# A change to a kernel

A Trainium2 kernel in raw Bass. Each change is traced through the code before it is run; then its result is given, and at the end why.

## The inputs

From the reference program:

~~~python
D_MODEL = 1024
BATCH = 1
SEQ = 256
DEPTH = 2
HEAD_DIM = 64
MIX_WIDTH = D_MODEL
FOX_HEADS = MIX_WIDTH // (4 * HEAD_DIM)
MOBA_HEADS = MIX_WIDTH // (4 * HEAD_DIM)
RWKV_HEADS = MIX_WIDTH // (2 * HEAD_DIM)
FOX_WIDTH = FOX_HEADS * HEAD_DIM
MOBA_WIDTH = MOBA_HEADS * HEAD_DIM
RWKV_WIDTH = RWKV_HEADS * HEAD_DIM
RWKV_DECAY_LORA = 64
RWKV_ICLR_LORA = 64
RWKV_GATE_LORA = 160
RWKV_GN_EPS = 64e-5
FOX_IN = 3 * FOX_WIDTH + FOX_HEADS
MOBA_IN = 3 * MOBA_WIDTH
RWKV_IN = 3 * RWKV_WIDTH + RWKV_DECAY_LORA + RWKV_ICLR_LORA + RWKV_GATE_LORA
IN_WIDTH = FOX_IN + MOBA_IN + RWKV_IN
FOX_QBLOCK = 128
MOBA_BLOCK = 256
MOBA_TOPK = 3
MOBA_QCHUNK = 32
ROPE_THETA = 500000.0
ROPE_DIM = HEAD_DIM // 4
FFN_DIM = 2816
MEM_LEN = 256
XATTN_HEADS = 4
XATTN_HEAD_DIM = 128
XATTN_WIDTH = XATTN_HEADS * XATTN_HEAD_DIM
NORM_EPS = 1e-6
CONV_WIDTH = 512
CONV_KSIZE = 3
ATTN_HEADS = 8
ATTN_WIDTH = ATTN_HEADS * HEAD_DIM
IDX_HEADS = 8
IDX_DIM = 64
INDEX_TOPK = 256
Q_BLOCK = 128
def setup_inputs(seed=0):
    out = dict(first_inputs(seed))
    for name, value in second_inputs(seed + 1).items():
        if name != "x":
            out[name + "_2"] = value
    return out
def setup_inputs(seed=0):
    import zlib
    import numpy as np
    out = dict(_drawn_inputs(seed))
    spreads = {}
    factors = {'ffn1_norm': 2.978,
     'fox_q_gain': 8.0,
     'fox_k_gain': 8.0,
     'moba_q_gain': 8.0,
     'moba_k_gain': 8.0,
     'rwkv_k_k': 4.614,
     'rwkv_ln_w': 4.202,
     'rwkv_ln_b': 3.519,
     'xattn_norm': 8.0,
     'xattn_mem_norm': 8.0,
     'xattn_q_gain': 8.0,
     'xattn_k_gain': 8.0,
     'ffn2_norm': 3.615,
     'q_norm_g_2': 29.268,
     'k_norm_g_2': 32.713,
     'norm_g_2': 2.811,
     'pool_scale_2': 8.0}
    for name, (base, spread) in spreads.items():
        noise = np.random.default_rng([zlib.crc32(name.encode()), seed]).standard_normal(out[name].shape)
        drawn = base * np.exp(spread * noise) if base else spread * noise
        out[name] = __import__('jax').numpy.asarray(drawn.astype(out[name].dtype))
    for name, factor in factors.items():
        out[name] = (out[name] * factor).astype(out[name].dtype)
    return out
~~~

## The kernel

This version passes the check below. Parts that the changes do not touch are left out, as marked.

~~~python
import numpy as np
import concourse.bass as bass
from concourse import mybir
F32 = mybir.dt.float32
F32R = mybir.dt.float32r
BF16 = mybir.dt.bfloat16
I32 = mybir.dt.int32
ACT = mybir.ActivationFunctionType
ALU = mybir.AluOpType
AX = mybir.AxisListType.X
P = 128
S = 256
NT = S // P
# ... lines 14 to 18 left out
ZR = 1824
HD = 64
# ... lines 21 to 28 left out
STREAM = UNITS + RING
assert UNITS1 % RING == 0 and UNITS2 % RING == 0
EPS = 1e-6
GN_EPS = 64e-5
NEG = -1e30
TAKEN = -3e38
ZQ, ZK, ZV, ZF, ZN = ZR, ZR + 512, ZR + 1024, ZR + 1536, ZR + 1540
PC = {n: 512 * i for i, n in enumerate(["q", "k", "v", "iq", "ik"])}
PC["iw"] = PC["ik"] + 64
# ... lines 38 to 44 stand in the diff
R_FB = ZR + 512 * 9
R_N = R_FB + 4
PW_NORM, PW_CONV, PW_N = 0, 8, 20
Q_GQ, Q_GK, Q_PS, Q_N = 0, 512, 1024, 1536
def constants():
    s = np.arange(P)[:, None]
    t = np.arange(P)[None, :]
    same = (s // 64) == (t // 64)
    c = {}
    c["ident"] = (s == t)
# ... lines 55 to 67 stand in the diff
    for g, w in enumerate((2, 4, 8, 16)):
        for q in range(S):
            lo = max(0, q - w + 1)
            band[g, lo:q + 1, q] = 1.0 / min(q + 1, w)
        band[g] -= np.eye(S)
    c["band"] = band.reshape(4, NT, P, S).transpose(2, 0, 1, 3).reshape(P, -1)
    inv = (500000.0 ** (-np.arange(0, 16, 2) / 16.0)).astype(np.float32)
    c["inv"] = np.repeat(inv[None, :], P, 0)
    inv2 = np.float32(1.0) / (10000.0 ** (np.arange(0, 64, 2) / 64.0)).astype(np.float32)
    ang = (np.arange(S, dtype=np.float32)[:, None] * inv2[None, :]).astype(np.float32).astype(np.float64)
# ... lines 78 to 88 left out
class Token:
    def __init__(self, sem, val):
        self.sem, self.val = sem, val
class Engine:
# ... lines 93 to 95 left out
    def wait(self, *toks):
        for t in toks:
            if t is None:
                continue
            if isinstance(t, (list, tuple)):
                self.wait(*t)
            elif not isinstance(t.val, int):
                self.e.wait_ge(t.sem, t.val)
            elif self.seen.get(id(t.sem), 0) < t.val:
                self.seen[id(t.sem)] = t.val
                self.e.wait_ge(t.sem, t.val)
    def done(self, ins):
        self.n += 1
        ins.then_inc(self.sem, 1)
        return Token(self.sem, self.n)
class Program:
# ... lines 112 to 117 left out
        self.last_v = None
# ... lines 119 to 136 left out
        self.SM = sb("small", [P, 512], F32)
# ... lines 138 to 140 left out
        self.PS = nc.alloc_psum_tensor("ps", [P, 8 * 512], F32)
# ... lines 142 to 146 left out
    def V(self, method, *args, after=(), **kw):
        self.dve.wait(self.last_v, *after)
        self.last_v = self.dve.done(method(*args, **kw))
        return self.last_v
    def A(self, out, in_, func, after=(), **kw):
        self.act.wait(*after)
        return self.act.done(self.act.e.activation(out, in_, func, **kw))
    def bank(self, b, n=512, nb=1):
        return self.PS[:, b * 512:b * 512 + (n if nb == 1 else nb * 512)]
    def mem(self, *shape):
        n = int(np.prod(shape))
        v = self.arena[:, self.top:self.top + n]
        self.top += n
        assert self.top <= self.arena_n, (self.top, self.arena_n)
        if len(shape) == 1:
            return v
        names = "abcd"[:len(shape)]
        return v.rearrange(f"p ({' '.join(names)}) -> p {' '.join(names)}", **dict(zip(names, shape)))
    def c(self, name):
        o, n = COFF[name]
        return self.C[:, o:o + n]
    def event(self, name, val):
        return Token(self.ev[name], val)
    def split_next(self):
# ... lines 171 to 173 left out
        use = self.scope_use + m // RING
        self.act.e.wait_ge(self.s_load[i], use * 16 + 16)
        self.act.e.wait_ge(self.s_mm, n + 1)
        self.act.e.activation(self.whi[i][:, :, :], self.raw[i][:, :, :], ACT.Copy).then_inc(self.s_hi, 1)
        self.dve.e.wait_ge(self.s_hi, n + 1)
        self.dve.e.tensor_tensor(self.wlo[i][:, :, :], self.raw[i][:, :, :], self.whi[i][:, :, :].bitcast(F32),
                                 ALU.subtract).then_inc(self.s_lo, 1)
    def products(self, jobs, ahi, alo, after=()):
# ... lines 182 to 205 left out
    def gemm_steps(self, banks, nk, kt0=0, width=512, toks=None, after=(), first=True):
# ... lines 207 to 213 left out
    def rstd(self, out, ss, n, eps, tok):
        self.dve.wait(tok)
        t = self.dve.done(self.dve.e.tensor_scalar(out, ss, 1.0 / n, eps, ALU.mult, ALU.add))
        return self.power(out, t)
# ... lines 218 to 221 left out
    def turn(self, cols, banks, gain=None, kt0=0, ready=None):
        toks, left = [None] * kt0, {}
        for k, src in enumerate(cols):
            b = banks[k % len(banks)]
            self.pe.wait(ready[k] if isinstance(ready, list) else ready, left.get(b))
# ... lines 227 to 243 left out
    def norm_turn(self, src, gain, banks, halves, slot=0, junk=None):
        toks = self.turn([[src[:, t, k * P:(k + 1) * P] for t in range(NT)] for k in range(8)], banks, gain,
                         ready=[halves[k // 4] for k in range(8)])
        rs, ss = (self.SM[:, o:o + NT] for o in (72 + 4 * slot, 74 + 4 * slot))
# ... lines 248 to 260 left out
    def project(self, nk, toks, after=()):
# ... lines 262 to 266 left out
    def ffn_in(self, j, toks=None):
        after = [] if toks else [self.event("h_ready", 2 * j)]
# ... lines 269 to 275 left out
        for t in range(NT):
# ... lines 277 to 280 left out
            self.dve.e.scalar_tensor_tensor(self.H[:, t, :], self.bank(4 + t)[:, 256:512], self.rs[0][t],
                                            self.SG[:, t, :], ALU.mult, ALU.mult).then_inc(self.ev["h_ready"], 1)
    def ffn_turn(self, j, first=False):
# ... lines 284 to 291 left out
        for kk in range(2):
            self.act.wait(self.event("h_turned", 2 * j + (kk + 1)))
            self.act.e.activation(self.HHI[:, kk, :], self.bank(6 + kk, S), ACT.Copy).then_inc(self.ev["ht_hi"], 1)
            self.dve.wait(self.event("ht_hi", 2 * j + (kk + 1)))
            self.dve.e.tensor_tensor(self.HLO[:, kk, :], self.bank(6 + kk, S), self.HHI[:, kk, :].bitcast(F32),
                                     ALU.subtract).then_inc(self.ev["ht_lo"], 1)
    def ffn_out(self, j):
        toks = []
# ... lines 300 to 316 left out
    def ffn(self, gain, jb, halves):
        toks = self.norm_turn(self.X, gain, [6, 7, 0, 1, 2, 3], halves)
        self.ffn_in(jb, toks)
        self.pe.wait(toks)
        for b in range(4):
            self.pe.e.matmul(self.bank(b), self.zero[:, 0:P], self.zero[:, :], start=True, stop=False,
                             skip_group_check=True)
# ... lines 324 to 331 left out
        toks = self.ffn_out(jb + NJ - 1)
        return [self.add_half(h, [h, 2 + h], 0.5, toks[h]) for h in range(2)]
    def column_group(self, dst, g, col, width, banks, before, toks=(), func=None):
        tok = yield from self.gemm_steps(
            banks, 8, width=width, after=[*toks, self.event("z_act", before + 2), self.event("z_dve", before + 2)])
        cols = slice(col, col + width) if isinstance(col, int) else bass.ds(col, width)
        self.act.wait(tok)
        self.act.e.activation(dst[:, 0, cols], self.bank(banks[0], width), func or ACT.Copy,
                              scale=self.rs[0][0]).then_inc(self.ev["z_act"], 1)
        if func is None:
            self.dve.wait(tok)
            self.dve.e.tensor_scalar(dst[:, 1, cols], self.bank(banks[1], width), self.rs[0][1], None,
                                     ALU.mult).then_inc(self.ev["z_dve"], 1)
        else:
            self.act.e.activation(dst[:, 1, cols], self.bank(banks[1], width), func,
# ... lines 347 to 355 left out
            for u in range(2):
                g = i * 2 + u
                self.drain(self.column_group(dst, g, g * 512, 512, [2 * u, 2 * u + 1], g - 1))
        self.loop(count, 8, body)
        return [self.event("z_act", 2 * count + 2), self.event("z_dve", 2 * count + 2)]
    def weave(self, *threads, pace=(1.0, 1.0)):
        clocks = [[0.0, n, t] for n, t in enumerate(threads)]
        while clocks:
            now = min(clocks, key=lambda c: (c[0], c[1]))
# ... lines 365 to 371 stand in the diff
        e.wait(ready)
        x3 = x.rearrange("p (h d) -> p h d", h=nh)
        t = e.done(e.e.tensor_tensor(tmp, x, x, ALU.mult))
        e.wait(t)
        t = e.done(e.e.tensor_reduce(sm, tmp.rearrange("p (h d) -> p h d", h=nh), AX, ALU.add))
        t = self.rstd(sm, sm, hd, EPS, t)
        yield 1.5 + nh * hd / 500
        e.wait(t)
        t = e.done(e.e.tensor_tensor(x3, x3, sm.unsqueeze(2).to_broadcast([P, nh, hd]), ALU.mult))
# ... lines 381 to 384 left out
    def rope(self, x, nh, half, cos, sin, tmp, ready):
        e = self.dve
        e.wait(ready)
        x1, x2 = x[:, :, 0:half], x[:, :, half:2 * half]
        cb, sb = (a.unsqueeze(1).to_broadcast([P, nh, half]) for a in (cos, sin))
        v = tmp[:, 0:3 * nh * half].rearrange("p (a h d) -> p a h d", a=3, h=nh)
# ... lines 391 to 395 left out
        e.e.tensor_tensor(x1, x1, v[:, 0], ALU.subtract)
        return e.done(e.e.tensor_tensor(x2, v[:, 2], v[:, 1], ALU.add))
    def turn_plain(self, dst, src, n, b, ready, gain=None, free=None, on=None):
        self.pe.wait(ready, free)
        for k in range(n):
            ins = self.pe.e.transpose(self.bank(b)[:, k * P:(k + 1) * P], src[:, k * P:(k + 1) * P], self.c("ident"))
        tp = self.pe.done(ins)
        e = on or self.act
        e.wait(tp)
        v = self.bank(b, n * P).rearrange("p (k c) -> p k c", k=n)
        if e is self.act:
            return e.done(e.e.activation(dst, v, ACT.Copy, scale=gain if gain is not None else 1.0))
        if gain is not None:
            return e.done(e.e.tensor_scalar(dst, v, gain, None, ALU.mult))
        return e.done(e.e.tensor_copy(dst, v))
    def softmax_pv(self, nh, hd, SB, nk, v_of, out, PT, tok, free, banks_t, bank_o, res):
        dve, act, pe = self.dve, self.act, self.pe
        mx, sm = self.SM[:, 32:32 + nh], self.SM[:, 48:48 + nh]
# ... lines 414 to 428 left out
        left, ready = {}, {}
        for g in range(0, len(todo), per):
            b = banks_t[(g // per) % len(banks_t)]
            part = todo[g:g + per]
            pe.wait(te[part[-1][0]], left.get(b), free)
# ... lines 434 to 446 left out
        for h in range(nh):
            for k in range(nkt):
                pe.wait(ready[h, k])
# ... lines 450 to 454 left out
        tp = pe.done(ins)
        dve.wait(tp, tr)
        o3 = self.bank(bank_o, nh * hd).rearrange("p (h d) -> p h d", h=nh)
        self.last_v = dve.done(dve.e.tensor_tensor(out.rearrange("p (h d) -> p h d", h=nh), o3,
                                                   sm.unsqueeze(2).to_broadcast([P, nh, hd]), ALU.mult))
        res[:] = [self.last_v, tp]
        yield 0.8
    def load(self, name, dst, src):
        assert name not in self.loaded
        self.loaded[name] = True
        self.nc.scalar.dma_start(dst, src).then_inc(self.dma[name], 16)
        return Token(self.dma[name], self.layer_no * 16 + (self.dma_base[name] + 16))
    def attention(self, par, rows, t_z, banks):
        Z = self.Z
# ... lines 469 to 471 left out
        QT, KT, SB, PT = self.mem(2, S), self.mem(2, S), self.mem(4, S), self.mem(8 * P)
        for t_ in range(NT):
# ... lines 474 to 477 left out
        tmp = SB.rearrange("p h k -> p (h k)")
# ... lines 479 to 487 left out
        self.V(v.scalar_tensor_tensor, LF, f, 0.0, ab, ALU.min, ALU.subtract, after=[t])
# ... lines 489 to 492 left out
        for t_ in range(NT):
# ... lines 494 to 508 left out
        free = None
        for fox in (True, False):
# ... lines 511 to 525 left out
            for qt in range(NT):
                nk = P * (qt + 1)
                qs = slice(qt * P, (qt + 1) * P)
                pe.wait(tq, t_lf, free, self.last_v)
                for h in range(4):
                    hp, po = h // 2, HD * (h % 2)
                    out = self.bank((even, odd)[h % 2])[:, hp * S:hp * S + nk]
                    ins = pe.e.matmul(out, QT[po:po + HD, hp, qs], KT[po:po + HD, hp, 0:nk], start=True, stop=not fox,
                                      skip_group_check=True)
                    if fox:
                        for st in range(qt + 1):
                            cum = self.c("cum")[:, st * S:(st + 1) * S]
                            pe.e.matmul(out, cum[:, qs], LF[:, st, h:h + 1].to_broadcast([P, nk]), start=False,
                                        stop=False, skip_group_check=True)
                            ins = pe.e.matmul(out, LN[:, st, h:h + 1].to_broadcast([P, P]), cum[:, 0:nk],
                                              start=False, stop=st == qt, skip_group_check=True)
# ... lines 542 to 544 left out
                for g in range(2):
                    ps = self.bank((even, odd)[g]).rearrange("p (s k) -> p s k", s=2)
                    dst = SB[:, g::2, :]
                    mask = self.c("causal").unsqueeze(1).to_broadcast([P, 2, P])
                    t_s = self.V(v.scalar_tensor_tensor, dst[:, :, nk - P:nk], ps[:, :, nk - P:nk], scale, mask,
                                 ALU.mult, ALU.add, after=[tp, free])
                    if qt:
                        t_s = self.V(v.tensor_scalar, dst[:, :, 0:P], ps[:, :, 0:P], scale, None, ALU.mult)
                yield 1
                res = []
                yield from self.softmax_pv(4, HD, SB[:, :, 0:nk], nk,
                                           lambda h, k: Z[:, k, ZV + off + h * HD:ZV + off + (h + 1) * HD],
                                           Z[:, qt, ZQ + off:ZQ + off + 256], PT, t_s, free, [bt, odd], even, res)
                self.t_att, free = res
    def rwkv(self, par, rows, lora, t_z, banks, base):
        Z, act, pe = self.Z, self.act, self.pe
# ... lines 561 to 585 stand in the diff
        t = self.V(v.memset, ZS[0:1, :], 0.0, after=[t_z])
# ... lines 587 to 607 stand in the diff
            pe.wait(ta, t0)
            for i, w in enumerate((128, 128, 32)):
                ins = pe.e.transpose(self.bank(B0)[0:w, i * P:(i + 1) * P], L[:, i * P:i * P + w], self.c("ident"))
            tp = pe.done(ins)
            self.A(LT[:, 0:2, :], self.bank(B0, 256).rearrange("p (k c) -> p k c", k=2), ACT.Copy, after=[tp])
            ta = self.A(LT[0:32, 2, :], self.bank(B0)[0:32, 256:384], ACT.Copy)
            yield 2.5
            pe.wait(ta, lora)
            W = self.LORA
            pe.e.matmul(self.bank(B1), LT[0:64, 0, :], W[0:64, 0, :], start=True, stop=True)
            pe.e.matmul(self.bank(B2), LT[64:128, 0, :], W[64:128, 0, :], start=True, stop=True)
            pe.e.matmul(self.bank(B3), LT[:, 1, :], W[:, 1, :], start=True, stop=False)
            tp = pe.done(pe.e.matmul(self.bank(B3), LT[0:32, 2, :], W[0:32, 2, :], start=False, stop=True))
            yield 3.5
            self.V(v.tensor_tensor, T1, self.bank(B1), rows[:, R_W0:R_W0 + 512], ALU.add, after=[tp])
# ... lines 623 to 629 stand in the diff
            pe.wait(t_ld)
            tp = pe.done(pe.e.matmul(self.bank(B1), self.c("cum64"), T1, start=True, stop=True))
            for hp in range(4):
                ins = pe.e.matmul(self.bank(B2)[:, 2 * hp:2 * hp + 2], T1[:, hp * P:(hp + 1) * P], self.c("ones64"),
                                  start=True, stop=True, skip_group_check=True)
            tw = pe.done(ins)
            t_cx = self.V(v.tensor_tensor, T4, self.bank(B1), T1, ALU.subtract, after=[tp])
            self.A(T2, self.bank(B1), ACT.Exp, after=[tp, t_cx])
            self.A(T3, self.bank(B1), ACT.Exp, scale=-1.0)
# ... lines 639 to 645 stand in the diff
            t = self.power(sm, t)
# ... lines 647 to 656 stand in the diff
            self.V(v.tensor_tensor, T7, T7, T5, ALU.mult)
# ... lines 658 to 755 stand in the diff
                    pe.e.matmul(self.bank(B2)[:, cols], T3[co, cols], U[co, cols], start=True, stop=False,
# ... lines 757 to 788 stand in the diff
        K, VV = self.mem(NT, 512), self.mem(NT, 512)
        MEM = self.arena[:, self.top - 2048:self.top].rearrange("p (t d) -> p t d", t=NT)
        kt = self.KT.rearrange("p h k -> p (h k)")
        self.VV = VV
        act.wait(self.t_att)
        t_mem = self.load("d_mem", MEM, self.a["mem"].rearrange("(t p) d -> p t d", p=P))
        yield 4
        toks = self.norm_turn(MEM, pv[:, PV_MEM:PV_MEM + 8], banks, [t_mem, t_mem], slot=1, junk=kt)
        rs = self.rs[1]
        yield 6
        b = banks[:2]
        tok = yield from self.gemm_steps(b, 8, toks=toks, after=[toks])
        t_k = [self.A(K[:, t, :], self.bank(b[t]), ACT.Copy, after=[tok, self.t_rs[1]], scale=rs[t])
               for t in range(NT)][-1]
        tok = yield from self.gemm_steps(b, 8, after=[t_k])
        self.t_v = [self.A(VV[:, t, :], self.bank(b[t]), ACT.Copy, after=[tok], scale=rs[t]) for t in range(NT)][-1]
        self.t_kt = []
        tmp, sm = self.Z[:, 0, ZK:ZK + 512], self.SM[:, 116:120]
        for t_ in range(NT):
            self.last_v = t = yield from self.head_norm(K[:, t_, :], 4, P, tmp, sm, [t_k, self.last_v])
            yield 1
            self.t_kt.append(self.turn_plain(self.KT[:, :, t_ * P:(t_ + 1) * P], K[:, t_, :], 4, banks[2], t,
                                             gain=pv[:, PV_XK:PV_XK + 1], free=self.t_kt[-1:]))
    def cross_attention(self, halves):
# ... lines 813 to 817 left out
        QT, tmp = self.mem(4, S), self.mem(512)
        SB, PT, O = self.mem(4, S), self.mem(8 * P), self.mem(NT, 512)
        sm = self.SM[:, 0:4]
        toks = self.norm_turn(self.X, pv[:, PV_X:PV_X + 8], [4, 5, 6, 7], halves)
# ... lines 822 to 825 left out
        for t_ in range(NT):
            t = self.drain(self.head_norm(Q[:, t_, :], 4, P, tmp, sm, [t_q[t_], *toks, self.last_v]))
# ... lines 828 to 830 left out
        free = None
        for qt in range(NT):
            pe.wait(tq, self.t_kt, free)
            for h in range(4):
                ins = pe.e.matmul(self.bank(6 + h // 2)[:, (h % 2) * S:(h % 2 + 1) * S],
                                  QT[:, h, qt * P:(qt + 1) * P], self.KT[:, h, :], start=True, stop=True,
                                  skip_group_check=True)
# ... lines 838 to 843 left out
            free = res[1]
        toks = self.turn([[O[:, t, k * P:(k + 1) * P] for t in range(NT)] for k in range(4)], [4, 5, 6, 7],
                         ready=self.last_v)
        self.top = mark
        return self.project(4, toks, after=[self.last_v])
    def block1(self):
        a = self.a
        self.top = 0
        self.XN, self.H, self.SG = self.mem(NT, D), self.mem(NT, 256), self.mem(NT, 256)
        rows, self.LORA, pv, self.Z = self.mem(R_N), self.mem(3, 512), self.mem(48), self.mem(NT, ZN)
        self.PV = pv
        fixed = self.top
        def sources(first):
            return [[self.Z[:, t, first + k * P:first + (k + 1) * P] for t in range(NT)] for k in range(4)]
        def side(par, t_rows, toks, mark):
            widths = [512, 512, ZN - 6 * 512]
            for n, w in enumerate(widths):
                g = 4 + n
                t_z = yield from self.column_group(self.Z, g, 512 * g, w, [0, 1], g)
            yield from self.attention(t_rows, rows, t_z, [0, 1, 2])
            self.top = mark
            yield from self.memory_kv(par, [0, 1, 2])
            self.t_turned = self.turn(sources(ZQ), [2], ready=(self.t_att, self.t_kt))
            yield 3
            yield from self.gemm_steps([0, 1], 4, toks=self.t_turned, after=[self.t_v])
        def layer(l):
            par = self.load("d_par", pv[:, 0:PV_N], a["pv1"][bass.ds(l, 1)].rearrange("a p n -> p (a n)"))
            t_rows = self.load("d_rows", rows, a["rows1"][bass.ds(l, 1)].rearrange("a b n -> (a b) n").to_broadcast(
                [P, R_N]))
            lora = self.load("d_lora", self.LORA, a["lora"][bass.ds(l, 1)].rearrange("a k p n -> p (a k) n"))
            halves = self.ffn(pv[:, PV_FFN1:PV_FFN1 + 8], 0, [par, par])
            toks = self.norm_turn(self.X, pv[:, PV_MIX:PV_MIX + 8], [4, 5, 6, 7], halves)
# ... lines 876 to 882 stand in the diff
            for h in range(2):
                tok = self.gemm([2 * h, 2 * h + 1], 4, kt0=4, toks=toks, first=False)
                halves.append(self.add_half(h, [2 * h, 2 * h + 1], 1.0, tok))
            self.top = fixed
            halves = self.cross_attention(halves)
            self.ffn(pv[:, PV_FFN2:PV_FFN2 + 8], NJ, halves)
        self.layers(UNITS1, layer)
    def layers(self, per, layer):
        base = self.done_units
# ... lines 892 to 895 left out
        with self.nc.Fori(0, DEPTH, engines=self.compute) as l:
            for e in self.engines:
                e.n, e.seen = 0, {}
            self.last_v = None
# ... lines 900 to 911 left out
        self.last_v = None
    def block2(self):
# ... lines 914 to 917 left out
        self.XN = self.mem(NT, D)
        Pm, rows, PW, pv, band = self.mem(NT, PN), self.mem(Q_N), self.mem(4, P), self.mem(24), self.mem(4, NT, S)
# ... lines 920 to 928 left out
        def conv_and_pool(ready, par, t_rows, t_pw, b):
            left = None
            for g2 in range(2):
                pe.wait(ready["pu"], t_band, left)
# ... lines 933 to 941 left out
            for t in range(NT):
                pe.wait(left, t_pw)
# ... lines 944 to 970 left out
        def side(toks, par, t_rows, t_pw):
            silu = {"pg", "cg", "ag"}
            ready = {}
            extras = conv_and_pool(ready, par, t_rows, t_pw, 2)
            names = ["pu", "pg", "cb", "cc", "cx", "cg", "ag"] + ["mg"] * 6
            for n, name in enumerate(names):
                g = 5 + n
                func = ACT.Silu if name in silu else ACT.Sigmoid if name == "mg" else None
                ready[name] = yield from self.column_group(Pm, g, P2 + 512 * n, 512, [0, 1], g, func=func)
                if n:
                    yield next(extras, 0)
            t1 = self.A(self.AHI[:, 0:4, :], CV, ACT.Copy, after=[self.t_conv, *ready["mg"]])
            t1 = self.V(v.tensor_tensor, self.ALO[:, 0:4, :], CV, self.AHI[:, 0:4, :].bitcast(F32), ALU.subtract,
                        after=[t1])
            left = ready["mg"]
            for h in range(2):
                tok = yield from self.gemm_steps([0, 1], 4, toks=[t1] * 4, after=[left])
                left = self.merge(merged, col, 0, h, [0, 1], tok)
                yield 0
            toks = self.turn([[col(t, "pu")[:, k * P:(k + 1) * P] for t in range(NT)] for k in range(4)],
                             [2], kt0=4, ready=(self.t_pool, self.t_branch))
            yield 3
            for h in range(2):
                tok = yield from self.gemm_steps([0, 1], 4, kt0=4, toks=toks, after=[left])
                left = self.merge(merged, col, 2, h, [0, 1], tok)
            self.t_side = left
        def layer(l):
            par = self.load("d_par", pv[:, 0:PW_N], a["pv2"][bass.ds(l, 1)].rearrange("a p n -> p (a n)"))
            t_rows = self.load("d_rows", rows, a["rows2"][bass.ds(l, 1)].rearrange("a b n -> (a b) n").to_broadcast(
                [P, Q_N]))
            t_pw = self.load("d_lora", PW, a["poolw"][bass.ds(l, 1)].rearrange("a g p n -> p (a g) n"))
            toks = self.norm_turn(self.X, pv[:, PW_NORM:PW_NORM + 8], [4, 5, 6, 7], [par, par])
            self.column_loop(Pm, 2, toks)
# ... lines 1004 to 1010 stand in the diff
                             [4, 5, 6, 7], ready=t1)
            ready = []
            for h in range(2):
                banks = [2 * h, 2 * h + 1]
                tok = self.gemm(banks, 4, toks=toks, after=[t1])
                ready += [self.merge(merged, col, 1, h, banks, tok)] * 4
            toks = self.turn([[merged[t][:, k * P:(k + 1) * P] for t in range(NT)] for k in range(8)], [4, 5, 6, 7],
                             ready=ready)
            self.project(8, toks, after=[ready[-1]])
        self.layers(UNITS2, layer)
    def merge(self, merged, col, branch, h, banks, tok):
        v = self.dve.e
        for t in range(NT):
            g = col(t, "mg", 512, branch * D + h * 512)
            last = self.V(v.tensor_tensor, g, self.bank(banks[t]), g, ALU.mult, after=[tok])
            if branch:
                m = merged[t][:, h * 512:(h + 1) * 512]
                last = self.V(v.tensor_tensor, m, m, g, ALU.add)
# ... lines 1029 to 1032 left out
    def sparse_attention(self, Pm, col, rows, t_rows, t_p, banks):
# ... lines 1034 to 1036 left out
        xn = self.XN.rearrange("p a b -> p (a b)")
        QT, KT = (xn[:, i * 1024:(i + 1) * 1024].rearrange("p (h k) -> p h k", h=4) for i in range(2))
        IQT, IKT, SB, PT = self.mem(4, S), self.mem(S), self.mem(8, S), self.mem(16 * P)
        score, M2, SC = self.mem(S), self.mem(S), self.SM[:, 128:384]
        tmp = SB.rearrange("p a b -> p (a b)")
        IK2 = self.SM[:, 384:512]
        sm = self.SM[:, 0:16]
# ... lines 1044 to 1069 left out
        free = None
        last = t1
        def scores(A, B):
            pe.wait(tq, free, last)
            for h in range(8):
                bk, slot, po = s_banks[2 * (h // 4) + h % 2], (h // 2) % 2, HD * (h % 2)
# ... lines 1076 to 1078 left out
        for qt in range(NT):
# ... lines 1080 to 1083 left out
            act.wait(free, last)
            for n, bk in enumerate(s_banks):
                h0 = 4 * (n // 2) + n % 2
# ... lines 1087 to 1108 left out
            for n, bk in enumerate(s_banks):
                h0 = 4 * (n // 2) + n % 2
# ... lines 1111 to 1117 left out
            last, free = res
# ... lines 1119 to 1143 left out
        for _ in range(AHEAD):
# ... lines 1145 to 1161 left out
def units(w, cols=None):
# ... lines 1163 to 1168 left out
    both = np.stack([w_in[:, :FFN].reshape(D, NJ, 256), w_in[:, FFN:].reshape(D, NJ, 256)], 2)
    both = both.reshape(4, 2, P, NJ, 512).transpose(3, 0, 2, 1, 4).reshape(NJ, 4, P, 1024)
# ... lines 1171 to 1175 left out
def kernel(**inputs):
# ... lines 1177 to 1201 left out
    for l in range(DEPTH):
# ... lines 1203 to 1210 left out
        rows2.append(np.concatenate([np.tile(n["q_norm_g_2"][l], 8), np.tile(n["k_norm_g_2"][l], 8),
# ... lines 1212 to 1227 left out
~~~

## The check

Each version is built for the chip and then run in the instruction-level simulator with its race detector on. The run must end, and the outputs must be finite and agree with the reference within bounds. A version can fail by a data race, a semaphore race, a deadlock, NaN or inf, wrong values, a read of memory that it has not written, or a refusal by the build. The simulator fills memory that was never written with NaN and refuses most reads of bytes that still belong to an earlier tile. The race detector takes semaphore waits and drains, with what follows from them, as order. Queue order serves between TensorE's matmuls and transposes, except in the row-tile case below; on another engine it does not order a compute instruction's write after an earlier compute instruction's read, whatever the distance. It also counts as data races, when nothing orders them, two engines on one PSUM bank and 32-partition quadrant, reads included; two matmuls from different row tiles of one tiling mode into one bank and quadrant; and two Pool instructions in which different Q7 cores both read or both write the same 16 partitions, the cores being counted from each operand's start partition. A wait on an engine's compute instruction covers its earlier compute instructions. Most reads of SBUF or PSUM bytes last written under another tensor's name are refused, padding included.

## Change 1, to the kernel above

~~~diff
--- before.py
+++ after.py
@@ -38,7 +38,7 @@
 P2 = PC["iw"] + 8
 PC.update({n: P2 + 512 * i for i, n in enumerate(["pu", "pg", "cb", "cc", "cx", "cg", "ag", "mg"])})
 PN = PC["mg"] + 3 * D
-RWKV_WORDS = 4096 + 3 * 512 + 2048 + 2 * 512
+RWKV_WORDS = 2560 + 3 * 512 + 2048 + 2 * 512
 PV_FFN1, PV_MIX, PV_X, PV_MEM, PV_FFN2, PV_XQ, PV_XK, PV_N = 0, 8, 16, 24, 32, 40, 41, 42
 R_MU = 0
 R_W0, R_A0, R_KK, R_KA, R_RK, R_LW, R_LB, R_GQ, R_GK = (ZR + 512 * i for i in range(9))
@@ -55,13 +55,13 @@
     c["cum64"] = (s <= t) & same
     c["ones64"] = np.concatenate([(s // 64 == 0), (s // 64 == 1)], 1)
     c["cum"] = np.concatenate([(s + P * k) <= np.arange(S)[None, :] for k in range(NT)], 1)
-    up_strict, up_incl = (s < t) & same, (s <= t) & same
-    c["mask4"] = np.concatenate([up_strict, up_incl, up_strict, up_incl], 1)
+    i, j = s % 64, np.arange(64)[None, :]
+    c["ident64"] = i == j
+    c["mask4"] = np.concatenate([i < j, i <= j, i < j, i <= j], 1)
     for lv in range(6):
         b = 1 << lv
-        low = ((s // (2 * b)) == (t // (2 * b))) & ((s // b) % 2 == 1) & ((t // b) % 2 == 0)
-        c[f"low{lv}"] = low
-    c["lowT0"] = c["low0"].T
+        c[f"low{lv}"] = ((i // (2 * b)) == (j // (2 * b))) & ((i // b) % 2 == 1) & ((j // b) % 2 == 0)
+    c["lowT0"] = ((i // 2) == (j // 2)) & (i % 2 == 0) & (j % 2 == 1)
     c["bd"] = (s // 64 == t // 64)
     c["causal"] = np.where(t <= s, 0.0, NEG)
     band = np.zeros((4, S, S))
@@ -365,7 +365,6 @@
             try:
                 now[0] += next(now[2]) * pace[now[1]]
             except StopIteration:
-                print("CLK", now[:2])
                 clocks.remove(now)
     def head_norm(self, x, nh, hd, tmp, sm, ready, gain=None):
         e = self.dve
@@ -561,25 +560,24 @@
         v = self.dve.e
         B0, B1, B2, B3, B4 = banks
         side_top, self.top = self.top, base
-        shared = self.mem(4096)
+        shared = self.mem(2560)
         ZS = shared[:, 0:ZR]
         T1, T2, T4, T5, T7 = (shared[:, i * 512:(i + 1) * 512] for i in range(5))
+        L, LT = T2[:, 0:288], T4[:, 0:384].rearrange("p (k c) -> p k c", k=3)
+        MK = shared[:, 0:2048].rearrange("p (h a c) -> p h a c", h=8, a=4)
         T3, T6, T8 = (self.mem(512) for _ in range(3))
         TA = self.mem(4, 4, P)
-        MK = shared.rearrange("p (h a c) -> p h a c", h=8, a=4)
         RHS, ST = self.mem(512), self.mem(4, P)
-        mk0 = shared[:, 2560:4096]
         assert self.top == base + RWKV_WORDS
         self.top = side_top
-        L, LT = mk0[:, 0:288], mk0[:, 512:512 + 384].rearrange("p (k c) -> p k c", k=3)
-        ZS2 = self.XN.rearrange("p a b -> p (a b)")[:, 0:ZR]
         xn = self.XN.rearrange("p a b -> p (a b)")
-        TI, TIT = (xn[:, i * 1024:(i + 1) * 1024].rearrange("p (h c) -> p h c", h=8) for i in range(2))
-        hh = [self.H.rearrange("p a b -> p (a b)"), self.SG.rearrange("p a b -> p (a b)")]
-        XG = [x.rearrange("p (h c) -> p h c", h=4) for x in hh]
+        ZS2 = xn[:, 0:ZR]
+        TI, TIT = (xn[:, i * 512:(i + 1) * 512].rearrange("p (h c) -> p h c", h=8) for i in range(2))
+        G, GN = [T6, xn[:, 1024:1536]], xn[:, 1536:2048]
+        XG = [x.rearrange("p a b -> p (a b)")[:, 0:256].rearrange("p (h c) -> p h c", h=4) for x in (self.H, self.SG)]
         U, WCM = rows[:, 0:512], rows[:, 512:1536].rearrange("p (c h d) -> p c h d", c=2, h=4)
-        sm = self.SM[:, 0:8]
-        sm2, sm3, WC, MU = self.SM[:, 8:16], self.SM[:, 16:24], self.SM[:, 24:32], self.SM[:, 64:72]
+        sm, sm3, WC, MU = self.SM[:, 0:8], self.SM[:, 16:24], self.SM[:, 24:32], self.SM[:, 64:72]
+        bonus = [self.SM[:, 8:16], self.SM[:, 56:64]]
         act.wait(t_z)
         shifted = [self.load("d_shift1", ZS2[1:P, :], Z[0:P - 1, 1, 0:ZR]),
                    self.load("d_shift1_row", ZS2[0:1, :], Z[P - 1:P, 0, 0:ZR])]
@@ -587,21 +585,28 @@
         act.wait(t)
         shifted.append(self.load("d_shift0", ZS[1:P, :], Z[0:P - 1, 0, 0:ZR]))
         mu = rows[:, R_MU:R_MU + ZR]
-        for t_, z in ((1, ZS2), (0, ZS)):
-            zt = Z[:, t_, 0:ZR]
-            self.V(v.tensor_tensor, z, z, zt, ALU.subtract, after=[*shifted, par])
-            self.V(v.tensor_tensor, z, z, mu, ALU.mult)
-            self.V(v.tensor_tensor, zt, zt, z, ALU.add)
-            yield 6
+        pool = self.pool
+        pool.wait(*shifted, par, t_z)
+        t_shift = None
+        for out, a, b, op in ((ZS2, ZS2, Z[:, 1, 0:ZR], ALU.subtract), (ZS2, ZS2, mu, ALU.mult),
+                              (Z[:, 1, 0:ZR], Z[:, 1, 0:ZR], ZS2, ALU.add)):
+            pool.wait(t_shift)
+            t_shift = pool.done(pool.e.tensor_tensor(out, a, b, op))
+        zt = Z[:, 0, 0:ZR]
+        self.V(v.tensor_tensor, ZS, ZS, zt, ALU.subtract, after=[*shifted, par])
+        self.V(v.tensor_tensor, ZS, ZS, mu, ALU.mult)
+        self.V(v.tensor_tensor, zt, zt, ZS, ALU.add)
+        yield 6
         self.V(v.memset, ST, 0.0)
+        later = iter(())
         decay = -float(np.exp(-0.5))
         h3 = lambda x: x.rearrange("p (h d) -> p h d", h=8)
         bc = lambda s: s.unsqueeze(2).to_broadcast([P, 8, HD])
         for t_ in range(NT):
             r, k, val = (Z[:, t_, i * 512:(i + 1) * 512] for i in range(3))
             zl = Z[:, t_, 3 * 512:ZR]
-            t0 = self.last_v
-            self.A(L[:, 0:64], zl[:, 0:64], ACT.Tanh, after=[t0])
+            t0 = [self.last_v, t_shift if t_ else None]
+            self.A(L[:, 0:64], zl[:, 0:64], ACT.Tanh, after=t0)
             self.A(L[:, 64:128], zl[:, 64:128], ACT.Copy)
             ta = self.A(L[:, 128:288], zl[:, 128:288], ACT.Sigmoid)
             yield 1.5
@@ -623,7 +628,7 @@
             t = self.V(v.tensor_tensor, T5, self.bank(B2), rows[:, R_A0:R_A0 + 512], ALU.add)
             self.A(T1, T1, ACT.Sigmoid, after=[t])
             t_a = self.A(T5, T5, ACT.Sigmoid)
-            t_g = self.A(T6, self.bank(B3), ACT.Copy)
+            t_g = self.A(G[t_], self.bank(B3), ACT.Copy)
             yield 2.5
             t_ld = self.V(v.tensor_scalar, T1, T1, decay, None, ALU.mult, after=[t_a])
             yield 1
@@ -639,7 +644,7 @@
             self.A(T4, T4, ACT.Exp)
             t_e = self.A(WC, self.bank(B2, 8), ACT.Exp, after=[tw])
             yield 2
-            self.V(v.tensor_tensor, T7, k, rows[:, R_KK:R_KK + 512], ALU.mult)
+            self.V(v.tensor_tensor, T7, k, rows[:, R_KK:R_KK + 512], ALU.mult, after=t0)
             self.V(v.tensor_tensor, T8, T7, T7, ALU.mult)
             self.V(v.tensor_reduce, sm, h3(T8), AX, ALU.add)
             t = self.V(v.tensor_scalar, sm, sm, 1e-24, None, ALU.max)
@@ -647,10 +652,7 @@
             self.V(v.tensor_tensor, h3(T7), h3(T7), bc(sm), ALU.mult, after=[t])
             self.V(v.scalar_tensor_tensor, T8, T5, -1.0, rows[:, R_KA:R_KA + 512], ALU.add, ALU.mult)
             self.V(v.scalar_tensor_tensor, k, T8, 1.0, k, ALU.add, ALU.mult)
-            self.V(v.tensor_tensor, T8, r, k, ALU.mult)
-            self.V(v.tensor_tensor, T8, T8, rows[:, R_RK:R_RK + 512], ALU.mult)
-            self.V(v.tensor_reduce, sm2, h3(T8), AX, ALU.add)
-            yield 8
+            yield 6
             self.V(v.tensor_tensor, T2, r, T2, ALU.mult, after=[t_e])
             t_at = self.V(v.scalar_tensor_tensor, T4, T7, -1.0, T4, ALU.mult, ALU.mult)
             self.V(v.tensor_tensor, T8, k, T3, ALU.mult)
@@ -658,98 +660,107 @@
             t_bt = self.V(v.tensor_tensor, T3, T7, T3, ALU.mult)
             for c in range(2):
                 wc = WC.rearrange("p (h c) -> p c h", c=2)[:, c, :].unsqueeze(2).to_broadcast([P, 4, P])
-                self.V(v.tensor_tensor, WCM[:, c], wc, self.c("bd").unsqueeze(1).to_broadcast([P, 4, P]), ALU.mult)
+                pool.wait(t_e)
+                t_wcm = pool.done(pool.e.tensor_tensor(WCM[:, c], wc, self.c("bd").unsqueeze(1).to_broadcast(
+                    [P, 4, P]), ALU.mult))
             yield 4.5
             tt = [self.turn_plain(TA[:, i], src, 4, b, t_bt, free=[t_g, t_e, t_cx])
                   for i, (src, b) in enumerate(((T4, B0), (T2, B4), (T3, B3), (T8, B1)))]
+            self.V(v.tensor_tensor, GN, r, k, ALU.mult)
+            self.V(v.tensor_tensor, GN, GN, rows[:, R_RK:R_RK + 512], ALU.mult)
+            t_bonus = self.V(v.tensor_reduce, bonus[t_], h3(GN), AX, ALU.add)
             yield 2.5
+            chunks = [slice(0, HD), slice(HD, P)]
             t_mk = []
-            for h in range(8):
-                hp, po = h // 2, HD * (h % 2)
-                b = banks[h % 5]
-                pe.wait(tt, t_mk[h - 5] if h >= 5 else None)
-                out = self.bank(b)
-                pe.e.matmul(out[:, 0:256], TA[po:po + HD, 2, hp, :], TA[po:po + HD, 0:2, hp, :], start=True, stop=True,
-                            skip_group_check=True)
-                ins = pe.e.matmul(out[:, 256:512], TA[po:po + HD, 3, hp, :], TA[po:po + HD, 0:2, hp, :], start=True,
-                                  stop=True, skip_group_check=True)
+            for n, h0 in enumerate((0, 1, 4, 5)):
+                po = HD * (h0 % 2)
+                pe.wait(tt)
+                for i in range(2):
+                    hp = h0 // 2 + i
+                    for co in chunks:
+                        for a in range(2):
+                            out = self.bank(banks[n])[co, i * 256 + a * P:i * 256 + (a + 1) * P]
+                            ins = pe.e.matmul(out, TA[po:po + HD, 2 + a, hp, co], TA[po:po + HD, 0:2, hp, co],
+                                              start=True, stop=True, skip_group_check=True)
                 tp = pe.done(ins)
-                t_mk.append(self.V(v.tensor_tensor, MK[:, h].rearrange("p a c -> p (a c)"), out, self.c("mask4"),
-                                   ALU.mult, after=[tp]))
-                yield 0.9
-            b4 = lambda n: self.c(n).unsqueeze(1).to_broadcast([P, 4, P])
-            p4 = lambda b: self.bank(b).rearrange("p (h c) -> p h c", h=4)
+                mask = self.c("mask4").unsqueeze(1).to_broadcast([P, 2, 256])
+                t_mk.append(self.V(v.tensor_tensor, MK[:, h0:h0 + 3:2].rearrange("p h a c -> p h (a c)"),
+                                   self.bank(banks[n]).rearrange("p (h x) -> p h x", h=2), mask, ALU.mult,
+                                   after=[tp]))
+                yield 1.8
+            b4 = lambda n: self.c(n).unsqueeze(1).to_broadcast([P, 4, HD])
+            p4 = lambda b: self.bank(b, 4 * HD).rearrange("p (h c) -> p h c", h=4)
             for g in range(2):
-                nb = (B3, B4)[g]
+                nb = (B4, B0)[g]
                 pe.wait(t_mk)
                 for i in range(4):
-                    h = 2 * i + g
-                    ins = pe.e.matmul(p4(nb)[:, i, :], TA[HD * g:HD * (g + 1), 0, i, :],
-                                      TA[HD * g:HD * (g + 1), 2, i, :], start=True, stop=True, skip_group_check=True)
+                    for co in chunks:
+                        ins = pe.e.matmul(p4(nb)[co, i, :], TA[HD * g:HD * (g + 1), 0, i, co],
+                                          TA[HD * g:HD * (g + 1), 2, i, co], start=True, stop=True,
+                                          skip_group_check=True)
                 tp = pe.done(ins)
+                self.V(v.tensor_tensor, TIT[:, g::2, :], MK[:, g::2, 0, :], b4("lowT0"), ALU.mult)
+                self.V(v.tensor_tensor, TIT[:, g::2, :], TIT[:, g::2, :], b4("ident64"), ALU.add)
                 self.V(v.tensor_tensor, TI[:, g::2, :], p4(nb), b4("low0"), ALU.mult, after=[tp])
-                self.V(v.tensor_tensor, TI[:, g::2, :], TI[:, g::2, :], b4("ident"), ALU.add)
-                self.V(v.tensor_tensor, TIT[:, g::2, :], MK[:, g::2, 0, :], b4("lowT0"), ALU.mult)
-                self.V(v.tensor_tensor, TIT[:, g::2, :], TIT[:, g::2, :], b4("ident"), ALU.add)
-                yield 2.5
+                self.V(v.tensor_tensor, TI[:, g::2, :], TI[:, g::2, :], b4("ident64"), ALU.add)
+                yield 1.5
             ready = [self.last_v, self.last_v]
-            xb, tb = (B0, B2), (B1, B3)
+            xb, tb = (B1, B3), (B2, B4)
             for lv in range(1, 6):
                 tx = []
                 for g in range(2):
                     pe.wait(ready[g])
                     for i in range(4):
-                        h = 2 * i + g
-                        ins = pe.e.matmul(p4(xb[g])[:, i, :], MK[:, h, 0, :], TI[:, h, :], start=True, stop=True,
-                                          skip_group_check=True)
+                        for co in chunks:
+                            ins = pe.e.matmul(p4(xb[g])[co, i, :], MK[co, 2 * i + g, 0, :], TI[co, 2 * i + g, :],
+                                              start=True, stop=True, skip_group_check=True)
                     tp = pe.done(ins)
                     tx.append(self.V(v.tensor_tensor, XG[g], p4(xb[g]), b4(f"low{lv}"), ALU.mult, after=[tp]))
+                    next(later, None)
                     yield 0.9
                 ready = []
                 for g in range(2):
                     pe.wait(tx[g])
                     for i in range(4):
                         h = 2 * i + g
-                        ins = pe.e.matmul(p4(xb[g])[:, i, :], XG[g][:, i, :], TIT[:, h, :], start=True, stop=True,
-                                          skip_group_check=True)
-                        if lv < 5:
-                            ins = pe.e.matmul(p4(tb[g])[:, i, :], TIT[:, h, :], XG[g][:, i, :], start=True,
+                        for co in chunks:
+                            ins = pe.e.matmul(p4(xb[g])[co, i, :], XG[g][co, i, :], TIT[co, h, :], start=True,
                                               stop=True, skip_group_check=True)
+                            if lv < 5:
+                                ins = pe.e.matmul(p4(tb[g])[co, i, :], TIT[co, h, :], XG[g][co, i, :], start=True,
+                                                  stop=True, skip_group_check=True)
                     tp = pe.done(ins)
                     t = self.V(v.tensor_tensor, TIT[:, g::2, :], TIT[:, g::2, :], p4(xb[g]), ALU.add, after=[tp])
                     if lv < 5:
                         t = self.V(v.tensor_tensor, TI[:, g::2, :], TI[:, g::2, :], p4(tb[g]), ALU.add)
                     ready.append(t)
-                    yield 1.8
+                    next(later, None)
+                    yield 1.6
             y = self.bank(B4)
-            self.V(v.memset, RHS[HD:P, :], 0.0)
-            t = self.V(v.memset, U[HD:P, :], 0.0)
-            for c in range(2):
-                co = slice(HD * c, HD * (c + 1))
-                pe.wait(self.last_v)
+            t_s = self.last_v
+            for c, co in enumerate(chunks):
+                pe.wait(t_s)
                 for hp in range(4):
                     cols = slice(hp * P, (hp + 1) * P)
                     pe.e.matmul(self.bank(B0)[co, cols], TA[:, 0, hp, co], ST[:, hp, :], start=hp == 0, stop=False,
                                 skip_group_check=True)
+                for h in range(8):
+                    hc = slice(h * HD, (h + 1) * HD)
+                    ins = pe.e.matmul(self.bank(B0)[co, hc], MK[co, h, 2, :], val[co, hc], start=False, stop=True,
+                                      skip_group_check=True)
+                t = self.A(RHS[co, :], self.bank(B0)[co, :], ACT.Copy, after=[pe.done(ins)])
+                for hp in range(4):
+                    cols = slice(hp * P, (hp + 1) * P)
                     pe.e.matmul(y[co, cols], TA[:, 1, hp, co], ST[:, hp, :], start=hp == 0, stop=False,
                                 skip_group_check=True)
-                for h in range(8):
-                    hc = slice(h * HD, (h + 1) * HD)
-                    ins = pe.e.matmul(self.bank(B0)[co, hc], MK[:, h, 2, co], val[:, hc], start=False, stop=True,
-                                      skip_group_check=True)
-                tp = pe.done(ins)
                 yield 2.5
-                t = self.A(RHS[co, :], self.bank(B0)[co, :], ACT.Copy, after=[tp, t])
-                yield 0.7
                 pe.wait(t)
                 for h in range(8):
                     hc = slice(h * HD, (h + 1) * HD)
-                    ins = pe.e.matmul(self.bank(B1)[co, hc], TIT[:, h, co], RHS[:, hc], start=True, stop=True,
+                    ins = pe.e.matmul(self.bank(B1)[co, hc], TIT[co, h, :], RHS[co, hc], start=True, stop=True,
                                       skip_group_check=True)
-                tp = pe.done(ins)
-                yield 1.2
-                t = self.A(U[co, :], self.bank(B1)[co, :], ACT.Copy, after=[tp])
-                yield 0.7
+                t = self.A(U[co, :], self.bank(B1)[co, :], ACT.Copy, after=[pe.done(ins)])
+                yield 1.6
                 pe.wait(t)
                 for hp in range(4):
                     cols = slice(hp * P, (hp + 1) * P)
@@ -757,32 +768,44 @@
                                 skip_group_check=True)
                     ins = pe.e.matmul(self.bank(B2)[:, cols], T8[co, cols], val[co, cols], start=False, stop=True,
                                       skip_group_check=True)
-                tp = pe.done(ins)
-                yield 1.8
-                self.V(v.tensor_tensor, ST, ST, p4(B2), ALU.add, after=[tp])
-                self.V(v.tensor_tensor, ST, ST, WCM[:, c], ALU.mult)
-                yield 1.4
-            for h in range(8):
-                hc = slice(h * HD, (h + 1) * HD)
-                pe.e.matmul(y[:, hc], MK[:, h, 1, :], U[:, hc], start=False, stop=False, skip_group_check=True)
-                ins = pe.e.matmul(y[:, hc], MK[:, h, 3, :], val[:, hc], start=False, stop=True, skip_group_check=True)
-            tp = pe.done(ins)
-            y3 = h3(y)
-            yield 2
-            self.V(v.tensor_reduce, MU, y3, AX, ALU.add, after=[tp])
-            self.V(v.tensor_scalar, MU, MU, 1.0 / HD, None, ALU.mult)
-            self.V(v.tensor_tensor, h3(r), y3, bc(MU), ALU.subtract)
-            self.V(v.tensor_tensor, T2, r, r, ALU.mult)
-            self.V(v.tensor_reduce, sm3, h3(T2), AX, ALU.add)
-            t = self.rstd(sm3, sm3, HD, GN_EPS, self.last_v)
-            self.V(v.tensor_tensor, h3(r), h3(r), bc(sm3), ALU.mult, after=[t])
-            self.V(v.tensor_tensor, r, r, rows[:, R_LW:R_LW + 512], ALU.mult)
-            self.V(v.tensor_tensor, r, r, rows[:, R_LB:R_LB + 512], ALU.add)
-            yield 6
-            self.V(v.tensor_tensor, h3(T2), h3(val), bc(sm2), ALU.mult)
-            self.V(v.tensor_tensor, r, r, T2, ALU.add)
-            self.t_rwkv = self.V(v.tensor_tensor, r, r, T6, ALU.mult, after=[t_g])
-            yield 2
+                self.V(v.tensor_tensor, ST, ST, self.bank(B2).rearrange("p (h c) -> p h c", h=4), ALU.add,
+                       after=[pe.done(ins)])
+                t_s = self.V(v.tensor_tensor, ST, ST, WCM[:, c], ALU.mult, after=[t_wcm])
+                for h in range(8):
+                    hc = slice(h * HD, (h + 1) * HD)
+                    pe.e.matmul(y[co, hc], MK[co, h, 1, :], U[co, hc], start=False, stop=False,
+                                skip_group_check=True)
+                    ins = pe.e.matmul(y[co, hc], MK[co, h, 3, :], val[co, hc], start=False, stop=True,
+                                      skip_group_check=True)
+                yield 3
+            t_y = self.A(r, y, ACT.Copy, after=[pe.done(ins), t_bonus, t_at])
+            later = self.group_norm(r, val, rows, GN, MU, sm3, bonus[t_], G[t_], [t_y, t_g])
+        for _ in later:
+            yield 1.5
+    def group_norm(self, r, val, rows, tmp, MU, ss, bonus, gate, ready):
+        v = self.dve.e
+        h3 = lambda x: x.rearrange("p (h d) -> p h d", h=8)
+        bc = lambda s: s.unsqueeze(2).to_broadcast([P, 8, HD])
+        self.V(v.tensor_reduce, MU, h3(r), AX, ALU.add, after=ready)
+        self.V(v.tensor_scalar, MU, MU, 1.0 / HD, None, ALU.mult)
+        yield
+        self.V(v.tensor_tensor, h3(r), h3(r), bc(MU), ALU.subtract)
+        yield
+        self.V(v.tensor_tensor, tmp, r, r, ALU.mult)
+        yield
+        self.V(v.tensor_reduce, ss, h3(tmp), AX, ALU.add)
+        t = self.rstd(ss, ss, HD, GN_EPS, self.last_v)
+        self.V(v.tensor_tensor, h3(tmp), h3(val), bc(bonus), ALU.mult)
+        yield
+        self.V(v.tensor_tensor, h3(r), h3(r), bc(ss), ALU.mult, after=[t])
+        yield
+        self.V(v.tensor_tensor, r, r, rows[:, R_LW:R_LW + 512], ALU.mult)
+        yield
+        self.V(v.tensor_tensor, r, r, rows[:, R_LB:R_LB + 512], ALU.add)
+        yield
+        self.V(v.tensor_tensor, r, r, tmp, ALU.add)
+        yield
+        self.t_rwkv = self.V(v.tensor_tensor, r, r, gate, ALU.mult)
     def memory_kv(self, par, banks):
         pv, act = self.PV, self.act
         self.KT = self.mem(4, S)
@@ -876,7 +899,8 @@
             t_z = self.column_loop(self.Z, 2, [*halves, *toks])
             self.top = fixed + RWKV_WORDS
             rec = self.rwkv(t_rows, rows, lora, [*t_z, *toks], [3, 4, 5, 6, 7], fixed)
-            self.weave(rec, side(par, t_rows, toks, fixed + RWKV_WORDS))
+            self.weave(rec, side(par, t_rows, toks, fixed + RWKV_WORDS),
+                       pace=(1.0, 1.55))
             self.gemm([2, 3], 4, toks=self.t_turned, after=[self.t_kt, self.t_turned])
             toks = self.turn(sources(0), [4, 5, 6, 7], kt0=4, ready=(self.t_rwkv,))
             halves = []
@@ -1004,7 +1028,7 @@
             t_q = self.drain(self.column_group(Pm, 4, PC["ik"], 72, [0, 1], 4))
             self.top = rest
             self.weave(self.sparse_attention(Pm, col, rows, t_rows, [*t_q, *toks], [3, 4, 5, 6, 7]),
-                       side(toks, par, t_rows, t_pw))
+                       side(toks, par, t_rows, t_pw), pace=(2.1, 1.0))
             for t in range(NT):
                 t1 = self.V(v.tensor_tensor, col(t, "q"), col(t, "q"), col(t, "ag"), ALU.mult, after=[self.t_side])
             toks = self.turn([[col(t, "q")[:, k * P:(k + 1) * P] for t in range(NT)] for k in range(4)],
~~~

### Trace

1. The hunks, in order.
- `RWKV_WORDS` loses 1536 words; the side thread's arena base moves down.
- Constants: `mask4`, `low{lv}`, `lowT0` become 64-column forms; `ident64` is new.
- A `print` is removed.
- Layout: `shared` has 2560 words; `L` lies in T2, `LT` in T4, `MK` in `shared[0:2048]`; `TI`, `TIT`, `G[1]`, `GN` fill XN's four quarters; `bonus[1]` is `SM[:, 56:64]`.
- The shift of tile 1 moves to Pool (`t_shift`); `t0` becomes a list.
- The gate goes to `G[t_]`; the T7 product waits on `t0`; the bonus moves into `GN`.
- `WCM` is written by Pool (`t_wcm`).
- The MK, TI, inversion and chunk matmuls are split by `chunks`, the first three with changed banks; the `RHS` and `U` memsets go.
- `group_norm` is deferred through `later`; `r` is copied from `y` by ScalarE.
- Two `pace` values change.

2. Constants and shapes. `mask4` is 4×64 = 256 columns, broadcast to `[P, 2, 256]`; `MK[:, h0:h0+3:2]` is two heads of 256. In the MK matmul `out` is `[64, 128]` and the moving operand `TA[po:po+64, 0:2, hp, co]` has 2×64 elements. `h0` = 0, 1, 4, 5 gives heads (0,2), (1,3), (4,6), (5,7) with `hp` = 0,1 / 0,1 / 2,3 / 2,3. These agree. The word sum 2560 + 1536 + 2048 + 1024 matches the assert.

3. Pool shift. All operands are SBUF, start at partition 0 and span 128 partitions, so each core stays on its own 16. `pool.wait(*shifted, par, t_z)` precedes the chain and `pool.wait(t_shift)` links it. `shifted` holds all three DMAs. The definition of `self.pool` and its membership in `self.compute` lie in lines left out.

4. Does Pool's read of `mu` meet the later writes into `rows[0:1536]`? `WCM` is written by Pool after the shift, following `pool.wait(t_e)`. The last shift instruction waited on the `mu` multiply, so that read is complete before any later Pool instruction issues. VectorE's `mu` read precedes `t0`, which ScalarE waits on before `t_e`. The `U` write by ScalarE is treated in step 5.

5. `ZS2` is `xn[0:1824]`, read by the third Pool instruction. In tile 0 VectorE writes `GN` (`xn[1536:2048]`), `TI` and `TIT` over it. Is that write ordered after `t_shift`? For `t_ = 0`, `t0 = [last_v, None]`, so nothing waits there. `GN` is first written just after the `turn_plain` calls; that `V` carries only `last_v`. Two indirect routes exist.
- `t_wcm` covers earlier Pool instructions, but VectorE waits on it only at `t_s`, in the chunk loop, after `GN`, `TI` and `TIT` are written.
- `self.power(sm, t)` runs before `GN`, and VectorE waits on its token (`after=[t]`). Its body, lines 218 to 221, is left out. `rstd` calls it with a VectorE token and `head_norm` waits on the result, which fits any engine. If it issues on Pool, that wait covers `t_shift` and with it the `mu` read against `U`; if not, the write to `GN` is unordered.
The change uses `self.pool` without a hunk that defines it, so a Pool engine object already exists in the passing code, and no printed line uses it otherwise. The printed lines neither close this nor prove the race. For `U`, chunk 1 follows `t_s`; chunk 0 depends on the same route.

6. Row tiles. The Trainium skill, page "PSUM — Partial Sum Buffer", states that two TensorE writes from different row tiles of one tiling mode collide when they share a bank and quadrant.
- MK: `banks[n]` gets one `po` only. Banks B0, B1, B3 were read by the `turn_plain` copies, covered by `pe.wait(tt)`; B2 was last read at `t_e`, earlier on ScalarE than `tt`.
- TI: g = 0 uses rows 0–63 into B4, g = 1 rows 64–127 into B0, each after `pe.wait(t_mk)`.
- Inversion: row tile `co` writes partitions `co`, so the two row tiles hit different quadrants of `xb[g]` and `tb[g]`.
- B1 took MK n = 1 from rows 64–127 into partitions 0–63, later rows 0–63; `ready[g]` follows `t_mk`.
- B2 in the chunk loop: rows `co` write all 128 partitions. Chunk 1 begins with `pe.wait(t_s)`, which follows the chunk-0 `pe.done`.
- B0 and `y`: a K = 128 matmul then K = 64 matmuls on the same partitions are different tiling modes, outside the stated rule.

7. Bank sharing between engines. The `y` matmuls into B4 now issue while ScalarE copies B0: different banks. B4 was last read by VectorE at level 4 (`tb[1]`), before `t_s = self.last_v`. In chunk 1, B0 and B1 writes go to partitions 64–127, with the earlier ScalarE reads covered by `pe.wait(t)`. The `t_y` read of B4 precedes tile 1's `turn_plain` into B4: that waits on `t_e` in `free`, later on ScalarE. Accumulation: `start=hp == 0` clears B4 on the chunk's quadrants only, and nothing else writes B4 until the chunk ends.

8. Aliases in `shared`. `MK` covers T1, T2, the unused slot 1024–1536 and T4 or T5 according to the zip; five names take five slots, so it covers T1, T2, T4, T5. Its first write follows `tp`, which follows `tt`, hence the transposes of T4 and T2; T5's readers are earlier `V` calls. In tile 1, `L` (T2) is written after `t0`, which covers `t_s`, but the last `MK` readers are the `y` matmuls after it. ScalarE has already waited on their `pe.done` for `t_y`, which closes `L` and `LT`. VectorE's T1 write waits on a later TensorE token. `LT` is overwritten by `t_cx` after a `tp` later than its readers. `L` is overwritten by the Exp after the same `tp`.

9. Deferred `group_norm`. It has 8 yields and needs 9 `next` calls; tile 1's inversion supplies 20. `GN` in tile 1 is used for the bonus before those calls, all chained by `V`. `G[0]` and `bonus[0]` survive, since tile 1 writes `G[1]` and `bonus[1]`. `G[1]` overlaps `ZS2`; ScalarE waited on `t_shift` in tile 1's `t0`. `val` of tile 0 is unchanged. `t_y` waits on `t_bonus`, the last reader chain of `r`. `SM[56:64]` clears `softmax_pv`'s 48:52 in block 1. The final loop drains tile 1 and sets `t_rwkv`.

10. `WCM` rewrite in tile 1. Its tile-0 reader `t_s` is covered by `t0`, which ScalarE waits on before `t_e`; Pool waits on `t_e`. Tile 1's `WC` write follows `t_s`, which waited on `t_wcm`. Removed memsets: `RHS[co]` and `U[co]` are now read only on rows just written.

11. Pace. The interleaving shifts, with separate banks per thread; each wait refers to a token already issued, so no cycle forms. Events shared between block 2's threads sit partly in omitted lines.

12. Weighing. No fault is certain from the printed lines. The riskiest new access is VectorE's write of `GN`, `TI` and `TIT` over `ZS2` in tile 0, whose only candidate closing line is `after=[t]` on the `self.power` token, with that body unprinted. Every other suspicion closes on a printed wait. The forecast is a pass, with a data race on `xn` the main alternative.

Verdict before the run: it passes the check (chance of passing: 62 in 100).

### Result

The version failed with a data race.

~~~text
PsumBankConflict: PSUM bank conflict (core 0): DVE READ(ps) and the earlier PE WRITE(ps) both use PSUM bank 1, partitions 0-31, and nothing orders them: the earlier instruction is PE instruction #1624 and engine DVE is only synchronized with PE instructions through #1621.
Prior Instruction I-2408 :  PE Matmult out=[dt.float32@ps_set+768:[[4096, 128], [1, 128]]] in=[dt.float32@const_tables_set+258:[[1930, 128], [1, 128]], dt.float32@arena_set+28071:[[30792, 128], [0, 128]]] start_tensor_calc=False stop_tensor_calc=True tile_size=(128, 128) tile_position=(0, 0)  update:S[done_pe]++1
Current Instruction I-2413 : DVE TensorScalarPtr wait:S[done_dve]>=118 out=[dt.float32@arena_set+26268:[[30792, 128], [512, 2], [1, 128]]] in=[dt.float32@ps_set+512:[[4096, 128], [256, 2], [1, 128]], 0.125, dt.float32@const_tables_set+1666:[[1930, 128], [0, 2], [1, 128]]] op0=AluOpType.mult reverse0=False op1=AluOpType.add reverse1=False apply_transpose=False is_tensor_scalar_addr=False is_scalar_tensor_tensor=True is_tensor_tensor_scan=False negate_second_output=False  update:S[done_dve]++1
~~~

## Trying a fix

DVE's read of bank 1 (`ps+512`, the causal `scalar_tensor_tensor` in `attention`) is synchronized only through PE #1621; #1624, the `LN` matmul into `ps+768`, carries a `done_pe` increment. With `qt` = 0 a fox head issues three matmuls, so #1621 stands just before the last head's three and carries its own increment. The wait comes one increment short. `done` gives the next count when called, but attaches it to the instruction passed. The change's last `y` matmul is `ins`, then `yield 3` lets attention issue and take counts, and only then `pe.done(ins)` in `t_y` puts a late count on that older matmul. It fires earlier in queue order, so attention's waits are met one increment early. The repair must call `done` before the `yield`. Every other printed `pe.done` in the new chunk loop follows its matmul without a yield.

~~~diff
--- before.py
+++ after.py
@@ -778,6 +778,7 @@
                     ins = pe.e.matmul(y[co, hc], MK[co, h, 3, :], val[co, hc], start=False, stop=True,
                                       skip_group_check=True)
+                tp = pe.done(ins)
                 yield 3
-            t_y = self.A(r, y, ACT.Copy, after=[pe.done(ins), t_bonus, t_at])
+            t_y = self.A(r, y, ACT.Copy, after=[tp, t_bonus, t_at])
             later = self.group_norm(r, val, rows, GN, MU, sm3, bonus[t_], G[t_], [t_y, t_g])
         for _ in later:
~~~

Each count is now taken where its matmul is issued, so counts rise in queue order and attention's wait reaches #1624. `t_y` still waits for the last `y` matmul. Chunk 0 gains one numbered increment that nobody needs, which does no harm. The remaining risk is a second fault beyond the stop: tile 1's deferred `group_norm`, the reuse of `xn`, or left-out uses of `SM`. The printed waits cover what can be followed, so a pass is likelier. Chance of passing: 80 in 100.

The patched version passed the check.

The patched version passed, which confirms that taking the number before `yield 3` closes the race and that the check finds no second fault; it was not run on a chip. The patch cures the fault and gives up no overlap or part of the change; chunk 0's extra increment is harmless. Which matmul #1621 is depends on lines 542 to 544. It is the `y` matmul itself, if a yield stands between the heads.

## Why change 1 failed

The rule comes from the code: `done` numbers tokens in call order (`self.n += 1`), while `ins.then_inc` lands on whichever instruction is passed in. The numbers hold only if the calls follow TensorE queue order. Before the change, `tp = pe.done(ins)` stood ahead of `yield 2` after the `y` matmuls, which protected the unchanged `attention` lines.

A chip could go wrong too: the Trainium skill, page "PSUM — Partial Sum Buffer", states that two engines on one bank and quadrant at the same time raise an error and that colliding readers mostly get wrong data.

The trace in hindsight. Step 11 fell short: "each wait refers to a token already issued, so no cycle forms". It tested only for deadlock and assumed that a token's value belongs to its own instruction. Step 8 used the same call, "ScalarE has already waited on their `pe.done` for `t_y`". That holds for `rwkv`, but the step did not ask what the late call does to the other thread's tokens. Its "the unused slot 1024–1536" is also a slip: T4 lies in that slot, as the end of the same sentence implies. The diff showed both the removed `tp = pe.done(ins)` before `yield 2` and the late call after `yield 3`.

Step 12 forecast a pass, with a race on `xn` as the main alternative. Both were wrong, and its "Every other suspicion closes" covers only the suspicions that the steps had raised.

Step 5's suspicion, `GN`, `TI` and `TIT` written over `ZS2`, is not what the message reports. The patched version adds no wait there and passed, so the check found that access ordered. The closing wait is likely the one on the `self.power` token that step 5 named, but its body is left out.

To carry over. In a kernel whose generator threads share an engine's counted semaphore, check every moved `done(ins)` or `yield`: between an instruction and the call that numbers its increment, no later instruction of that engine may be numbered. A `yield` there is unsafe when it lets another thread do so. Such a slip can show as a race in the other thread's unchanged lines.
